# A change to a kernel

A Trainium2 kernel in raw Bass. Each change is traced through the code before it is run; then its result is given, and at the end why.

## The inputs

From the reference program:

~~~python
D_MODEL = 1024
BATCH = 1
SEQ = 512
DEPTH = 1
DILATED_GROUPS = ((128, 1), (512, 4), (2048, 16))
N_ATT_GROUPS = 3
ATT_HEADS_PER_GROUP = 4
ATT_HEAD_DIM = 128
ATT_WIDTH = N_ATT_GROUPS * ATT_HEADS_PER_GROUP * ATT_HEAD_DIM
ATT_OUT_WIDTH = ATT_HEADS_PER_GROUP * ATT_HEAD_DIM
ATT_Q_BLOCK = 128
ROPE_THETA = 500000.0
ROPE_DIMS = ATT_HEAD_DIM // 4
MLSTM_HEADS = 4
MLSTM_WIDTH = D_MODEL
MLSTM_HEAD_DIM = MLSTM_WIDTH // MLSTM_HEADS
MLSTM_CHUNK = 64
CONV_WIDTH = 4
D_FF = ((8 * D_MODEL // 3 + 127) // 128) * 128
RMS_EPS = 1e-6
COL_SIZES = (ATT_WIDTH, ATT_WIDTH, ATT_WIDTH, 2 * MLSTM_WIDTH, MLSTM_WIDTH, MLSTM_WIDTH,
             MLSTM_HEADS, MLSTM_HEADS, D_MODEL, D_MODEL)
IN_WIDTH = 3 * ATT_WIDTH + 4 * MLSTM_WIDTH + 2 * MLSTM_HEADS + 2 * D_MODEL
DEPTH_2 = 2
N_MIXERS = 2
N_HEADS = 16
HEAD_DIM = 64
N_KV_HEADS = 4
GROUP = N_HEADS // N_KV_HEADS
IDX_HEADS = 8
IDX_DIM = 64
TOPK_MAX = 256
Q_BLOCK = 128
ROPE_THETA_2 = 10000.0
CONV_WIDTH_2 = 3
def setup_inputs(seed=0):
    out = dict(first_inputs(seed))
    for name, value in second_inputs(seed + 1).items():
        if name != "x":
            out[name + "_2"] = value
    return out
def setup_inputs(seed=0):
    import zlib
    import numpy as np
    out = dict(_drawn_inputs(seed))
    spreads = {}
    factors = {'conv_b': 8.0,
     'mlstm_i_bias': 64.0,
     'ffn2_post_g': 3.201,
     'norm1_g_2': 6.359,
     'norm2_g_2': 8.0,
     'attn_q_norm_g_2': 8.0,
     'attn_k_norm_g_2': 8.0,
     'idx_k_ln_g_2': 8.0,
     'idx_k_ln_b_2': 8.0}
    for name, (base, spread) in spreads.items():
        noise = np.random.default_rng([zlib.crc32(name.encode()), seed]).standard_normal(out[name].shape)
        drawn = base * np.exp(spread * noise) if base else spread * noise
        out[name] = __import__('jax').numpy.asarray(drawn.astype(out[name].dtype))
    for name, factor in factors.items():
        out[name] = (out[name] * factor).astype(out[name].dtype)
    return out
~~~

## The kernel

This version passes the check below. Parts that the changes do not touch are left out, as marked.

~~~python
from contextlib import ExitStack
import numpy as np
import concourse.bass as bass
from concourse import mybir
F32 = mybir.dt.float32
F32R = mybir.dt.float32r
BF16 = mybir.dt.bfloat16
I32 = mybir.dt.int32
ALU = mybir.AluOpType
ACT = mybir.ActivationFunctionType
AX = mybir.AxisListType
P = 128
# ... lines 13 to 16 left out
FK = FF // P
EPS = 1e-6
NEG = -3.0e38
MASKED = -1.0e30
NRAW = 4
NSPL = 3
# ... lines 23 to 32 left out
STAGES = [
# ... lines 34 to 41 left out
for _stage in STAGES:
    _c0 = sum(n for _, n in SIZES)
# ... lines 44 to 48 left out
def constants():
# ... lines 50 to 55 left out
    near, last = np.where(d >= 0, 0.0, MASKED), np.where(d <= 0, 0.0, MASKED)
    by4, by16 = near, np.where((d >= 0) & (d % 4 == 0), 0.0, MASKED)
    fm[:, 0:3 * T] = np.concatenate([near, np.full_like(near, MASKED)] + 3 * [last, near] + 2 * [by4, by16], axis=1)
# ... lines 59 to 80 left out
class Tally:
# ... lines 82 to 85 left out
    def tick(self, sem, *event, n=1):
        self.count[sem] += n
        if event:
            self.mark(sem, *event)
        return self.sems[sem], n
    def mark(self, sem, *event):
        assert event not in self.value, event
        self.value[event] = (sem, self.count[sem])
    def at(self, *event):
        return ("pe", 1) if self.known is None else self.known[event]
# ... lines 96 to 100 left out
    def wait_ge(self, sem, value):
        if self.made.get(sem, 0) < value:
            self.made[sem] = value
            self.engine.wait_ge(self.sems[sem], value)
class Blank:
    def put(self, *a, **k):
        return self
    then_inc = wait_ge = dma_start = matmul = transpose = activation = put
    tensor_tensor = tensor_scalar = scalar_tensor_tensor = tensor_copy = reciprocal = tensor_reduce = put
    tensor_tensor_scan = max = match_replace = memset = put
class Behind:
# ... lines 112 to 120 left out
            if next(g, self) is self:
                self.work.remove(g)
    def finish(self):
        while self.work:
            self.step()
    def bank(self):
        while True:
            for b in self.order:
                if not self.busy[b]:
                    self.busy[b] = True
                    self.order.remove(b)
                    self.order.append(b)
                    return b
            yield
# ... lines 135 to 143 stand in the diff
    return range(2 * i, min(2 * i + 2, PAIRED))
def quarter(A, f, half, column):
    w = A["ffn_w_down_2"][f - 2].rearrange("(j b p) n -> p j b n", b=2, p=P)
    return w[:, :, half, 512 * column:512 * column + 512]
def sum_of(A, f, k):
    return A["sums"][f - 2][k].rearrange("(j p) n -> p j n", p=P)
def factor(A, f, mul, i):
    ap = sum_of(A, f, SUMS[mul]) if mul in SUMS else quarter(A, f, *PLAIN[mul])
    return ap[:, 2 * i:2 * i + len(steps_of(i)), :]
def weight_chunks(A):
    out, ring, users = [], [0], {}
    def put(pieces, nk, n, slot=None, after=None):
        if slot is None:
            slot = ring[0] % NSPL
            ring[0] += 1
            after = users.get(slot)
            users[slot] = len(out)
        out.append((pieces, nk, n, slot, after))
    def cols(w, c0, n=P, r0=0, nk=DK):
        put([(0, w[r0:r0 + nk * P, c0:c0 + n])], nk, n)
    def second(w, nk, where):
        for half in range(2):
            for e in range(nk // 2):
                tail = e - (nk // 2 - 4) if half and e >= nk // 2 - 4 else None
                pieces = [(0, w[2 * e * P:2 * (e + 1) * P, half * 512:(half + 1) * 512])]
                if tail is None:
                    put(pieces, 2, 512)
                elif tail == 0:
                    after = len(out) - 4 if nk > 8 else len(out) - 5
                    put(pieces, 2, 512, (where, 0), after)
                else:
                    put(pieces, 2, 512, (where, tail), after)
    def swiglu(wg, wu, wd):
        for n in range(FK):
            cols(wg, n * P)
            cols(wu, n * P)
        if wd is not None:
            second(wd, FK, "F")
    def by_products(f):
        first = len(out)
# ... lines 184 to 190 stand in the diff
    w = A["w_in"][0]
    put([(0, w[:, 8704:8736]), (32, w[:, 8708:8740])], DK, 64)
    for hd in range(4):
        for g in range(3):
            for base in (0, 1536, 3072):
                cols(w, base + (4 * g + hd) * P)
    for hd in range(4):
        for which in range(2):
            for c in range(2):
                cols(w, 4608 + (which * 8 + hd * 2 + c) * P)
        for base in (6656, 7680):
            for c in range(2):
                cols(w, base + hd * 256 + c * P)
    for n in range(DK):
# ... lines 205 to 209 left out
    second(A["w_out"][0], DK, "W")
# ... lines 211 to 217 left out
    second(A["attn_w_out_2"][0], DK, "D")
# ... lines 219 to 224 left out
    second(A["conv_w_out_2"][0], DK, "K")
# ... lines 226 to 229 left out
    0, 66, 135, 151, 167, 175, 241, 258, 266, 352, 376, 384, 470)
ON_POOL = range(DSA + 5, DOUT + 2)
FLUSH = (list(range(F1 + 8, F1 + 40, 7)) + list(range(MIX + 6, BR1 + 1, 7)) + [BR1 + 9, BR2 + 2, BR2 + 9]
         + list(range(F2 + 3, F2 + 40, 7)))
ANGLES, SINES = F2 + 30, F2 + 42
NORMED = {1: 4.0, 2: 1.0, 3: 4.0}
GATED = {4: (0, 0), 5: (0, 1), 6: (1, 0), 7: (1, 1)}
SHIFTED = {3: (0, 0), 4: (0, 1), 5: (1, 0), 6: (1, 1)}
def raw_part(m, j):
    _, nk, n, _, _ = m["plan"][j]
    return m["RAWD"][:, j % NRAW, 0:nk, :] if n == 512 else m["RAW"][:, j % NRAW, 0:nk, 0:n]
def weight_part(m, part, j):
    _, nk, n, slot, _ = m["plan"][j]
    if n != 512:
# ... lines 244 to 249 stand in the diff
def left(m, mul):
    U8, HX = m["U8R"], m["HX"]
    return {2: (U8[:, 3], U8[:, A21]), 6: (U8[:, 0], U8[:, S2]), 5: (HX[:, 0], U8[:, A11]), 1: (HX[:, 1], U8[:, S3]),
            4: (U8[:, 2], U8[:, S1]), 3: (U8[:, 3], U8[:, A12]), 7: (U8[:, 4], U8[:, 5])}[mul]
def left_ready(f, mul, j):
    if mul in (2, 6):
# ... lines 256 to 262 stand in the diff
    return ap.rearrange("p (b t) -> p b t", b=2)
def modulation(layer, c):
    row = {1: 0, 2: 1, 4: 2, 5: 3}.get(c // 2)
    return c % 2, None if row is None else 4 * layer + row
def vec(m, name, k=0):
    c = COL[name] + k
    return m["VT"][:, c:c + 1]
def shift_column(m, r, k):
    layer, j = SHIFTED[r]
    c = 48 * layer + 24 * j + k
    return m["MOD"][:, c:c + 1]
SMALL = dict(near=(0, 8), far=(8, 16), spread=(16, 48), moved=(48, 56), least=(56, 60), part=(60, 68), sum=(68, 72),
             back=(72, 76))
# ... lines 276 to 307 left out
def tensor_program(pe, t, m):
    w, at, tick, behind = Waits(pe, t.sems), t.at, t.tick, Behind()
    PS, C, TS, SETS = m["PS"], m["C"], m["TS"], m["SETS"]
# ... lines 311 to 317 left out
    def flush_due(i):
        if i in FLUSH:
            behind.work.append(ada_flush(FLUSH.index(i)))
    def ada_flush(a):
# ... lines 322 to 324 left out
        w.wait_ge(*at("ada sum", a))
# ... lines 326 to 338 left out
    def fm(x, b):
# ... lines 340 to 343 left out
        nk, wh, wl = plan[i][1], weight_part(m, "WH", i), weight_part(m, "WL", i)
        w.wait_ge(*at("lo", i))
        clear(b)
        for k in range(nk):
# ... lines 348 to 351 left out
            if k < nk - 1:
# ... lines 353 to 369 left out
    def head(r, banks):
        i0 = at_i["chunk"]
        at_i["chunk"] += len(banks)
        def part(c, t0, nt):
            i, n, b, cols = i0 + c, plan[i0 + c][2], banks[c], slice(t0 * P, (t0 + nt) * P)
            wh, wl = weight_part(m, "WH", i), weight_part(m, "WL", i)
# ... lines 376 to 389 left out
        for half in range(2):
            for c in range(len(banks)):
                if r == 0 and half == 0 and c == 0:
                    part(c, 0, 1)
                    part(c, 1, 1)
                else:
                    part(c, 2 * half, 2)
# ... lines 397 to 400 left out
    def down(r, x, nk):
        hi, lo, name = x
        n, i0 = nk // 2, at_i["chunk"]
        at_i["chunk"] += nk
        behind.finish()
        def piece(e, tb, half):
            i, ts = i0 + half * n + e, slice(tb * P, (tb + 1) * P)
            b, wh, wl = tb + 4 * half, weight_part(m, "WH", i), weight_part(m, "WL", i)
            w.wait_ge(*at("lo", i))
            if e == 0:
                clear(b)
            if name == ("O",):
                w.wait_ge(*at("o", tb, 0))
                w.wait_ge(*at("o", tb, 1))
            for j in range(2):
                k = 2 * e + j
                if name != ("O",):
                    w.wait_ge(*at(*name, k))
                pe.matmul(PS[:, b, :], hi[:, k, ts], wh[:, j, :], start=k == 0, stop=False)
                pe.matmul(PS[:, b, :], lo[:, k, ts], wh[:, j, :], start=False, stop=False)
                ins = pe.matmul(PS[:, b, :], hi[:, k, ts], wl[:, j, :], start=False, stop=k == nk - 1)
            return ins
        for half in range(2):
            for e in range(n - 4 * half):
                for tb in range(4):
                    ins = piece(e, tb, half)
# ... lines 427 to 430 left out
            if half == 0:
                t.mark("pe", "mm", i0 + n - 1)
        for tb in range(4):
            for e in range(n - 4, n):
                ins = piece(e, tb, 1)
# ... lines 436 to 443 left out
        t.mark("pe", "mm", i0 + 2 * n - 1)
# ... lines 445 to 449 left out
    def down_by_products(r, f):
        i0 = at_i["chunk"]
        at_i["chunk"] += len(LOADED)
        behind.finish()
        def piece(mul, i, rows):
            c = i0 + LOADED.index((mul, i))
            hi, lo = left(m, mul)
            wh, wl = weight_part(m, "WH", c), weight_part(m, "WL", c)
            w.wait_ge(*at("lo", c))
            for row in rows:
                b = BANK[mul] + row
                if i == 0 and mul in (2, 6, 5, 1):
                    clear(b)
                elif i == 0:
                    w.wait_ge(*at({4: "second", 3: "sum", 7: "difference"}[mul], r, row))
                for e, j in enumerate(steps_of(i)):
                    ts = slice(row * P, row * P + P)
                    w.wait_ge(*at(*left_ready(f, mul, j)))
                    pe.matmul(PS[:, b, :], hi[:, j, ts], wh[:, e, :], start=j == 0 and mul not in (4, 3), stop=False,
                              skip_group_check=True)
                    pe.matmul(PS[:, b, :], lo[:, j, ts], wh[:, e, :], start=False, stop=False, skip_group_check=True)
                    ins = pe.matmul(PS[:, b, :], hi[:, j, ts], wl[:, e, :], start=False, stop=j == PAIRED - 1,
                                    skip_group_check=True)
            if rows[-1] == 1:
                ins.then_inc(*tick("pe", "mm", c))
                if i == 5:
# ... lines 476 to 483 stand in the diff
            piece(7, i, (0,))
            if r < 7 and i in (3, 5):
                turn(r, i // 4)
        for i in range(2, 6):
            piece(7, i, (1,))
        for b in range(8):
            free.pop(b, None)
        for tb in range(2):
            for h in range(2):
                free[tb + 4 * h] = ("H", r, tb, h)
    def turn_vectors(g):
        c0, n = SIZES[g]
        w.wait_ge(*at("vs", g))
# ... lines 497 to 565 left out
    def attention(hd, s, tok):
# ... lines 567 to 578 left out
        ins.then_inc(*tick("pe", "s near", hd))
        free[2] = free[3] = ("sm near", hd)
# ... lines 581 to 607 left out
        for tb in range(4):
            ins = pe.matmul(PS[:, b, 4 * tb:4 * tb + 4], m["MOVE"][:, tb * P:(tb + 1) * P], small(m, "part")[:, 0:4],
# ... lines 610 to 616 left out
        for n, turn in enumerate(TURNS):
            b = yield from behind.bank()
            w.wait_ge(*at("pr far" if n < 2 else "pr near", hd))
# ... lines 620 to 739 left out
    xs = [TS[:, 0, :], TS[:, 1, :], m["ADA"][:, 0, :], m["ADA"][:, 1, :]]
# ... lines 741 to 900 left out
    def early():
# ... lines 902 to 904 left out
        for n in range(EARLY + 2):
            if n > 1:
                values(n - 2)
            if 0 < n <= EARLY:
# ... lines 909 to 914 left out
                for e in range(2):
                    t.mark("pe", "turned p", n - 1, e)
# ... lines 917 to 946 left out
    for n in range(EARLY, 38):
        if EARLY <= n - 3 < 32:
            values(n - 3)
        if n in OUT_AT:
            out_turned(BLOCKS[OUT_AT.index(n)])
# ... lines 952 to 964 left out
def scalar_program(a, t, m):
    w, at, tick, here, behind = Waits(a, t.sems), t.at, t.tick, t.here, Behind()
    PS, C, TS, SETS, NB, Y = m["PS"], m["C"], m["TS"], m["SETS"], m["NB"], m["Y"]
# ... lines 968 to 970 left out
    def act(out, of, func, *event, **k):
        return a.activation(out, of, func, **k).then_inc(*tick("act", *event))
# ... lines 973 to 988 left out
    def highs(upto):
        while at_i["split"] <= min(upto, CHUNKS - 1):
# ... lines 991 to 997 left out
            act(weight_part(m, "WH", j), raw_part(m, j), ACT.Copy, "hi", j)
# ... lines 999 to 1030 left out
    def high_turned(r, tb):
        ts = slice(tb * P, (tb + 1) * P)
        for h in range(2):
            w.wait_ge(*at("tr", r, tb, h))
            ps = PS[:, tb + 4 * h, :].rearrange("p (k t) -> p k t", t=P)
            if r and r not in SHIFTED:
                act(HH[:, 4 * h:4 * h + 4, ts], ps, ACT.Copy, "H", r, tb, h, "hi")
                continue
            for j in range(4):
# ... lines 1040 to 1042 left out
                else:
                    act(HH[:, k, ts], ps[:, j, :], ACT.Copy, *event, scale=vec(m, "ffn1_pre_g", k))
    def down(r, nk):
        n, i0 = nk // 2, at_i["chunk"]
        at_i["chunk"] += nk
# ... lines 1048 to 1062 left out
        highs(i0 + nk + 2)
# ... lines 1064 to 1080 left out
    def ffn(f, r):
        head()
        base = (F1, F2, F3, F4)[f]
        for n in range(FK):
# ... lines 1085 to 1092 left out
            if f < 2:
                w.wait_ge(*at("p", f, n))
                act(m["UH"][:, n, :], TS[:, 2 + n % 2, :], ACT.Copy, "U", f, "hi", n)
            elif n % 2:
                w.wait_ge(*at("sums", f, n // 2))
                act(m["U8R"][:, 0:4:3, n // 2, :], m["U8"][:, S2:A21 + 1, n // 2, :], ACT.Copy, "U", f, "hi", n // 2)
# ... lines 1099 to 1102 left out
    def down_by_products(r, f):
        i0 = at_i["chunk"]
        at_i["chunk"] += len(LOADED)
        behind.finish()
        U8, U8R = m["U8"], m["U8R"]
        def upto(mul, i):
            highs(i0 + LOADED.index((mul, i)))
        def near(i):
            w.wait_ge(*at("mm", i0 - 1))
            act(m["HX"][:, :, pair(i), :], U8[:, A11:S3 + 1, pair(i), :], ACT.Copy, "near", f, "hi", i)
        def later(i):
            w.wait_ge(*at("mm", i0 + LOADED.index((2, i))))
            act(U8R[:, 2:4, pair(i), :], U8[:, S1:A12 + 1, pair(i), :], ACT.Copy, "later", f, "hi", i)
        def last(i):
# ... lines 1117 to 1151 stand in the diff
            return
        square_x(r, 0)
        square_x(r, 1)
        highs(i0 + len(LOADED) + 1)
        high_turned(r, 0)
        highs(i0 + len(LOADED) + 2)
        high_turned(r, 1)
        square_x(r, 2)
        square_x(r, 3)
        high_turned(r, 2)
        high_turned(r, 3)
    w.wait_ge(*at("c"))
    a.activation(col(24), eps, ACT.Sqrt).then_inc(*tick("act"))
    square_x(0, 0)
# ... lines 1166 to 1211 left out
    def to_tokens(i, dst, tok):
        b = yield from behind.bank()
        w.wait_ge(*at("tt", i))
        act(dst, PS[:, b, :], ACT.Copy, "tok", i)
# ... lines 1216 to 1221 left out
    def att_project(hd, s, tok):
        for g in range(3):
            for which in range(3):
# ... lines 1225 to 1235 left out
                if g == 0:
                    act(dst, PS[:, b, :], ACT.Copy, "ev", i)
                else:
                    act(dst.rearrange("p (a u) -> p a u", a=4), by_remainder(PS[:, b, :]), ACT.Copy, "ev", i)
                behind.work.append((rope_first if which < 2 else to_tokens)(i, dst, tok))
    def attention(hd, s, tok):
        while len(tok) < 9:
            yield
        near, far = small(m, "near"), small(m, "far")
        yield from behind.to(1)
        yield from behind.to(1)
        w.wait_ge(*at("mx near", hd))
        for tb in range(4):
            pr = weighed(m, tb)[:, 0:256 if tb else P]
            act(pr, pr, ACT.Exp, *(("ex near", hd) if tb == 3 else ()), bias=near[:, tb:tb + 1], accum_out=near[:, 4 + tb:5 + tb])
# ... lines 1251 to 1260 left out
        part = small(m, "part")
        w.wait_ge(*at("part in", hd))
        act(part, part, ACT.Exp, "part", hd)
# ... lines 1264 to 1267 left out
        for n, turn in enumerate(TURNS):
# ... lines 1269 to 1273 left out
            act(TS[:, n, 0:c], PS[:, b, 0:c], ACT.Copy, "pt read", hd, n)
# ... lines 1275 to 1280 left out
        act(m["ATH"][:, hd, :], PS[:, 7, :], ACT.Copy, "at hi", hd)
# ... lines 1282 to 1289 left out
    def ml_project(hd, s, tok):
        for c in range(4):
# ... lines 1292 to 1296 left out
            act(raw_tile(m, len(raws)), PS[:, b, :], ACT.Copy, "ev", i)
            raws.append(i)
            behind.work.append(conv(s, i, SETS[:, s, c, :], tok))
        for c in range(2):
# ... lines 1301 to 1303 left out
            act(dst, PS[:, b, :], ACT.Copy, "ev", i)
# ... lines 1305 to 1310 left out
    def mlstm(hd, s, tok):
# ... lines 1312 to 1340 left out
        act(TS[:, 2, :], PS[:, b, :], ACT.Copy, "mrs", hd)
        behind.leave(b)
        yield
        for c in range(2):
# ... lines 1345 to 1347 left out
            act(m["MLH"][:, 2 * hd + c, :], ml[c], ACT.Copy, "ML", "hi", 2 * hd + c)
# ... lines 1349 to 1361 left out
    first = [SETS[:, 0, 8, :], m["FG"][:, 0:T], m["FG"][:, T:2 * T]]
    for n in range(DK):
# ... lines 1364 to 1367 left out
        act(first[n % 3], PS[:, b, :], ACT.Sigmoid, "ev", i)
        fm(), side_bank()
    behind.finish()
    for n in range(DK):
# ... lines 1372 to 1379 left out
        act(m["MGH"][:, n, :], TS[:, n % 4, :], ACT.Copy, "MG", "hi", n)
# ... lines 1381 to 1384 left out
    xs = [TS[:, 0, :], TS[:, 1, :], m["ADA"][:, 0, :], m["ADA"][:, 1, :]]
# ... lines 1386 to 1437 left out
    def indexer():
        while not {("qi", 0), ("qi", 1), ("qi", 2), ("qi", 3), "wi", "ki2"} <= known:
            yield
        rel, last = 0, None
        for tb in BLOCKS[1:]:
            W = (tb + 1) * P
            for hh in range(9):
                if hh < 8:
                    b = take_s()
                    w.wait_ge(*at("is", tb, hh))
                    if rel > 1:
                        w.wait_ge(*at("idx", tb if hh > 1 else last, (hh - 2) % 8))
# ... lines 1450 to 1453 left out
            last = tb
    def q_tile(c, j, i, b):
# ... lines 1456 to 1458 left out
        t.mark("act", "ev", i)
        yield
        yield from rope(j, ("q", c))
    def k_tile(c, j, i, b):
# ... lines 1463 to 1465 left out
        t.mark("act", "ev", i)
# ... lines 1467 to 1478 left out
        for e in range(2):
            src = m["KT"][64 * e:64 * e + 64, c, :]
            w.wait_ge(*at("roped", "k", c))
            act(m["KD"][0:64, 2 * c + e, :], src, ACT.Copy)
            act(m["KD"][64:128, 2 * c + e, :], src, ACT.Copy, "kd", 2 * c + e)
    def v_tile(c, j):
        b = yield from behind.bank()
        w.wait_ge(*at("v t", c))
        act(m["VV"][:, :, c * P:(c + 1) * P], PS[:, b, :].rearrange("p (t n) -> p t n", t=4), ACT.Copy, "vv", c)
        behind.leave(b)
        held[j] = False
    def copied(i, b, key, turned, n=P, scale=1.0):
        j = take_x(turned)
        w.wait_ge(*at("mm", i))
        act(xs[j][0:n], PS[0:n, b, :], ACT.Copy, "copied", *key, scale=scale)
# ... lines 1494 to 1505 left out
    def turned(p):
        W = (pairs[p][0] + 1) * P
        for e in range(2):
# ... lines 1509 to 1511 left out
            act(prob_part(m, p, e)[1], PS[:, 5 + e, 0:W], ACT.Copy, "prob read", p, e)
    def out_turned(tb):
        for h in range(2):
            w.wait_ge(*at("out turned", tb, h))
            act(m["OH"][:, 4 * h:4 * h + 4, tb * P:(tb + 1) * P],
                PS[:, OB[tb % 2][h], :].rearrange("p (k t) -> p k t", t=P), ACT.Copy, "o hi", tb, h)
    def early():
# ... lines 1519 to 1523 left out
        for n in range(EARLY + 2):
            if 0 < n <= EARLY:
                b = yield from behind.bank()
                w.wait_ge(*at("turned p", n - 1))
                act(m["PTE"][:, 2 * n - 2:2 * n, :], PS[:, b, 0:2 * P].rearrange("p (e t) -> p e t", e=2), ACT.Copy,
                    "prob read", n - 1, 1)
                t.mark("act", "prob read", n - 1, 0)
# ... lines 1531 to 1537 left out
    w.wait_ge(*at("ada sum", 23))
    w.wait_ge(*at("ada read", 23))
    j = copied(DSA, 4, ("ki",), ("roped", "ki"), 72)
    t.mark("act", "ev", DSA)
    first_qi = copied(DSA + 1, 0, ("qi", 0), ("roped", "qi", 0))
    t.mark("act", "ev", DSA + 1)
    act(m["IDB"][:, :], C[:, C_ID:C_ID + P], ACT.Copy, "ident", scale=-MASKED)
    behind.work.append(index_key(j))
    for c in range(4):
        if c:
            i, b = (fm(), side_bank()) if c > 1 else (DSA + 2, 1)
            j = copied(i, b, ("qi", c), ("roped", "qi", c))
            t.mark("act", "ev", i)
# ... lines 1551 to 1554 left out
    for c in range(2):
        i, b = fm(), side_bank()
        j = copied(i, b, ("v", c), ("vv", c))
        t.mark("act", "ev", i)
# ... lines 1559 to 1571 left out
    for n in range(EARLY, 38):
        if EARLY <= n - 2 < 32:
            turned(n - 2)
        if n in OUT_AT:
            out_turned(BLOCKS[OUT_AT.index(n)])
# ... lines 1577 to 1582 left out
    for n in range(DK):
# ... lines 1584 to 1588 left out
        act(TS[:, n % 2, :], PS[:, (0, 3)[n % 2], :], ACT.Copy, "ev", CONV + 3 * n)
        w.wait_ge(*at("y out", n))
        act(m["CVH"][:, n, :], TS[:, 2 + n % 2, :], ACT.Copy, "CV", "hi", n)
    down(6, DK)
    ffn(3, 6)
def vector_program(v, t, m):
    w, at, tick, here, behind = Waits(v, t.sems), t.at, t.tick, t.here, Behind()
    PS, C, TS, SETS, NB, Y, GP, GN = (m[n] for n in ("PS", "C", "TS", "SETS", "NB", "Y", "GP", "GN"))
# ... lines 1597 to 1599 left out
    def tt(out, x, y, op, *event):
        return v.tensor_tensor(out, x, y, op).then_inc(*tick("dve", *event))
# ... lines 1602 to 1611 left out
    def done():
        w.wait_ge(*here("dve"))
    def flush_due(i):
        if i in FLUSH:
            behind.work.append(ada_flush(FLUSH.index(i)))
# ... lines 1617 to 1630 left out
    def lows(upto):
        while at_i["split"] <= min(upto, CHUNKS - 1):
# ... lines 1633 to 1637 left out
            tt(weight_part(m, "WL", j), raw_part(m, j), weight_part(m, "WH", j).bitcast(F32), ALU.subtract, "lo", j)
# ... lines 1639 to 1655 left out
    def low_part(out, of, hi, source, *event):
        w.wait_ge(*at(*source))
        tt(out, of, hi.bitcast(F32), ALU.subtract, *event)
# ... lines 1659 to 1662 left out
    def tiles(r):
        T0, T1, GA = m["T0"], m["T1t"], m["GA"]
        if r in GATED:
            w.wait_ge(*at("gp", r))
            w.wait_ge(*at("t0", r))
            tt(GP[:, :, :], GP[:, :, :], T0[:, :, :], ALU.add)
        if r in SHIFTED:
            w.wait_ge(*at("gn", r))
            w.wait_ge(*at("t1", r))
            w.wait_ge(*at("ga", r))
            stt(GN[:, :, :], GN[:, :, :], 1.0, T1[:, :, :], ALU.add, ALU.add)
            done()
            tt(GN[:, :, :], GN[:, :, :], GA[:, :, :], ALU.mult)
    def first_half(r):
        tiles(r)
        w.wait_ge(*at("gp", r))
# ... lines 1679 to 1714 left out
    def low_turned(r, tb):
        ts_ = slice(tb * P, (tb + 1) * P)
        for h in range(2):
            w.wait_ge(*at("H", r, tb, h, "hi"))
            ps = PS[:, tb + 4 * h, :].rearrange("p (k t) -> p k t", t=P)
            if r and r not in SHIFTED:
                tt(HL[:, 4 * h:4 * h + 4, ts_], ps, HH[:, 4 * h:4 * h + 4, ts_].bitcast(F32), ALU.subtract, "H", r, tb, h)
                continue
            for j in range(4):
                k, event = 4 * h + j, ("H", r, tb, h) if j == 3 else ()
                hi = HH[:, k, ts_].bitcast(F32)
                if r:
                    stt(HL[:, k, ts_], ps[:, j, :], shift_column(m, r, k), hi, ALU.add, ALU.subtract, *event)
                else:
                    stt(HL[:, k, ts_], ps[:, j, :], vec(m, "ffn1_pre_g", k), hi, ALU.mult, ALU.subtract, *event)
    def down(r, nk):
        n, i0 = nk // 2, at_i["chunk"]
        at_i["chunk"] += nk
# ... lines 1733 to 1743 left out
        lows(i0 + nk + 2)
# ... lines 1745 to 1759 left out
    def angles():
# ... lines 1761 to 1771 left out
        ts1(kr, kr, ROUND, ALU.subtract)
# ... lines 1773 to 1793 left out
    def ffn(f, r, between=None):
        head()
        base = (F1, F2, F3, F4)[f]
        for n in range(FK):
# ... lines 1798 to 1803 left out
            if f > 1:
                j, out = n // 2, U8[:, S1:A12 + 1, n // 2, :] if n % 2 else U8[:, A21:A11 + 1:2, n // 2, :]
                tt(out, two_halves(s), two_halves(PS[:, bu, :]), ALU.mult, "p", f, n)
                t.mark("dve", "ev", base + 2 * n + 1)
                if n % 2:
                    done()
                    tt(U8[:, S2, j, :], U8[:, S1, j, :], U8[:, A12, j, :], ALU.subtract)
                    tt(U8[:, S1, j, :], U8[:, S1, j, :], U8[:, A21, j, :], ALU.subtract)
                    done()
                    tt(U8[:, S3, j, :], U8[:, A12, j, :], U8[:, S1, j, :], ALU.subtract, "sums", f, j)
                    low_part(U8R[:, S2:A21 + 1, j, :], U8[:, S2:A21 + 1, j, :], U8R[:, 0:4:3, j, :], ("U", f, "hi", j), "U", f, j)
# ... lines 1815 to 1818 left out
            t.mark("dve", "ev", base + 2 * n + 1)
# ... lines 1820 to 1826 left out
    U8, U8R, E = m["U8"], m["U8R"], m["ADA"]
    def down_by_products(r, f):
        i0 = at_i["chunk"]
        at_i["chunk"] += len(LOADED)
        behind.finish()
        def upto(mul, i):
            lows(i0 + LOADED.index((mul, i)))
        def near(i):
            w.wait_ge(*at("fourth", f, i))
            low_part(U8R[:, A11:S3 + 1, pair(i), :], U8[:, A11:S3 + 1, pair(i), :], m["HX"][:, :, pair(i), :],
                     ("near", f, "hi", i), "near", f, i)
        def later(i):
            low_part(U8R[:, S1:A12 + 1, pair(i), :], U8[:, S1:A12 + 1, pair(i), :], U8R[:, 2:4, pair(i), :],
                     ("later", f, "hi", i), "later", f, i)
        def scaled(b, h):
# ... lines 1842 to 1900 stand in the diff
        done()
        for row in range(2):
            onto(row, 1, 6 + row, "x", r, row)
        for row in range(2):
            onto(2 + row, 1, 6 + row, "part", r, 2 + row, 1)
        lows(i0 + len(LOADED) - 1)
        def seventh(row):
            w.wait_ge(*at("product", r, 7, row))
            scaled(2 + row, 0)
            done()
            onto(2 + row, 0, 2 + row, "x", r, 2 + row)
        if r == 7:
            seventh(0)
# ... lines 1914 to 1917 left out
        lows(i0 + len(LOADED) + 0)
        low_turned(r, 0)
        lows(i0 + len(LOADED) + 1)
        low_turned(r, 1)
        seventh(0)
        lows(i0 + len(LOADED) + 2)
# ... lines 1924 to 1944 left out
    def later_vectors():
        c0, c1 = SIZES[1][0], sum(SIZES[3])
# ... lines 1947 to 1950 left out
    def gates():
# ... lines 1952 to 1959 left out
        stt(lf, xf, 0.0, nz, ALU.min, ALU.subtract)
# ... lines 1961 to 1967 left out
        tt(ig, ig, cb, ALU.subtract, "av")
# ... lines 1969 to 2011 left out
    def attention(hd, s, tok):
        while len(tok) < 9:
            yield
        near, far, spread = small(m, "near"), small(m, "far"), small(m, "spread")
        moved, part, lowest = small(m, "moved"), small(m, "part"), small(m, "least")
        PR, OF4 = m["PR"], C[:, C_OF4:C_OF4 + 4]
        yield from behind.to(1)
        w.wait_ge(*at("s near", hd))
# ... lines 2020 to 2022 left out
        stt(PR[:, 0:2, :], PS[:, 2:4, :], SCALE, m["FMT"][:, 0:2 * T].rearrange("p (g t) -> p g t", g=2), ALU.mult, ALU.add,
            "sm near", hd)
        done()
        v.tensor_reduce(near[:, 0:4], PR[:, 0:2, :].rearrange("p g (h t) -> p (g h) t", h=2), AX.X, ALU.max,
                        negate=True).then_inc(*tick("dve", "mx near", hd))
# ... lines 2028 to 2035 left out
        w.wait_ge(*at("ex near", hd))
        tt(spread.rearrange("p (t x a) -> p t x a", t=4, x=2),
           near.rearrange("p (x t) -> p t x", x=2).unsqueeze(3).to_broadcast([P, 4, 2, 4]),
# ... lines 2039 to 2049 left out
        tt(part[:, 0:4], lowest, moved[:, 0:4], ALU.subtract)
        tt(part[:, 4:8], lowest, far[:, 0:4], ALU.subtract, "part in", hd)
        yield from behind.to(1)
        total_ = small(m, "sum")
        w.wait_ge(*at("part", hd))
        tt(moved[:, 0:4], part[:, 0:4], moved[:, 4:8], ALU.mult)
        tt(total_, part[:, 4:8], far[:, 4:8], ALU.mult)
# ... lines 2057 to 2061 left out
        tt(part[:, 0:4], part[:, 0:4], total_, ALU.mult)
        tt(part[:, 4:8], part[:, 4:8], total_, ALU.mult, "parts", hd)
        done()
        for n in range(4):
            pr = weighed(m, 4 + n)
            ts1(pr, pr, part[:, 4 + n:5 + n], ALU.mult, *(("pr far", hd) if n == 3 else ()))
# ... lines 2068 to 2078 left out
        for tb in range(4):
            pr = weighed(m, tb)[:, 0:256 if tb else P]
            ts1(pr, pr, back[:, tb:tb + 1], ALU.mult, *(("pr near", hd) if tb == 3 else ()))
# ... lines 2082 to 2089 left out
        t.mark("dve", "AT", hd)
# ... lines 2091 to 2102 left out
        for which in range(2):
# ... lines 2104 to 2110 left out
    def mlstm(hd, s, tok):
# ... lines 2112 to 2117 left out
        for sb in range(4):
            c = sb * 4 + hd
            ts(TS[:, sb, sb * P:T], PS[:, b, sb * P:T], AVT[:, c:c + 1], 0.0, ALU.subtract, ALU.max, "gap", hd, sb)
# ... lines 2121 to 2190 left out
    first = [SETS[:, 0, 8, :], m["FG"][:, 0:T], m["FG"][:, T:2 * T]]
    for n in range(DK):
# ... lines 2193 to 2196 left out
        tt(T1[:, n, :], first[n % 3], PS[:, b, :], ALU.mult, "ev", i2)
# ... lines 2198 to 2215 left out
    xs = [TS[:, 0, :], TS[:, 1, :], m["ADA"][:, 0, :], m["ADA"][:, 1, :]]
# ... lines 2217 to 2307 left out
    def choose():
        for tb in BLOCKS[1:]:
# ... lines 2310 to 2332 left out
            stt(MASK[:, tb, 0:W], gt, 1.0, eq, ALU.subtract, ALU.add, "mask", tb)
# ... lines 2334 to 2388 left out
    def by_tokens(tb):
        l = SM[:, 16 * (tb % 2):16 * (tb % 2) + 16]
        place = BLOCKS.index(tb)
        w.wait_ge(*at("values", PAIRS.index((tb, 7)), 1))
# ... lines 2393 to 2448 left out
    for n in range(EARLY, 38):
        if n + 1 in OUT_AT:
            by_tokens(BLOCKS[OUT_AT.index(n + 1)])
        if n - 1 in OUT_AT:
            out_low(BLOCKS[OUT_AT.index(n - 1)])
# ... lines 2454 to 2462 left out
    for n in range(DK):
# ... lines 2464 to 2481 left out
        t.mark("dve", "ev", i + 2)
# ... lines 2483 to 2485 left out
def pool_program(g, t, m):
    w, at, tick, here, behind = Waits(g, t.sems), t.at, t.tick, t.here, Behind()
    TS, A, VS, ADA, ASUM, CA = m["TS"], m["A"], m["VS"], m["ADA"], m["ASUM"], m["CA"]
    at_i = dict(loaded=0)
    def tt(out, x, y, op, *event):
        return g.tensor_tensor(out, x, y, op).then_inc(*tick("pool", *event))
    def ts1(out, x, s1, op0, *event):
        return g.tensor_scalar(out, x, s1, None, op0).then_inc(*tick("pool", *event))
    def load_ada(i):
        if i == at_i["loaded"] < 192:
# ... lines 2496 to 2499 left out
            g.dma_start(ADA[:, i % 2, :], A["ada_w_2"][i // 96][k * P:(k + 1) * P, c * 512:(c + 1) * 512]).then_inc(
                *tick(f"ada{i % 2}", "ada in", i, n=16))
    def ada_sums(first, last):
        for a in range(first, last):
            for k in range(8):
                i = 8 * a + k
                src = ADA[:, i % 2, :]
# ... lines 2507 to 2520 left out
            t.mark("pool", "ada sum", a)
# ... lines 2522 to 2526 left out
    for s in range(1, 4):
        row = 0
        for j, (name, n) in enumerate(STAGES[s]):
            last = ("vs", s) if j == len(STAGES[s]) - 1 else ()
            if n == 1:
                g.dma_start(VS[row:row + 1, s, 0:64], A[name]).then_inc(*tick(f"vs{s}", n=16))
                g.dma_start(VS[row:row + 1, s, 64:128], A[name]).then_inc(*tick(f"vs{s}", *last, n=16))
            else:
                g.dma_start(VS[row:row + n, s, :], rows(A[name])).then_inc(*tick(f"vs{s}", *last, n=16))
# ... lines 2536 to 2551 left out
    xs = [TS[:, 0, :], TS[:, 1, :], ADA[:, 0, :], ADA[:, 1, :]]
    ring, held = dict(x=0), [False] * 4
    known = set()
    at_i.update(chunk=DSA + 3, split=DSA + 5, slow=False)
    plan = m["plan"]
    def lows(upto):
        while at_i["split"] <= upto:
            j = at_i["split"]
            at_i["split"] += 1
            if j in ON_POOL:
                w.wait_ge(*at("hi", j))
                tt(weight_part(m, "WL", j), raw_part(m, j), weight_part(m, "WH", j).bitcast(F32), ALU.subtract, "lo", j)
# ... lines 2564 to 2649 left out
    U8, E, X, GP = m["U8"], m["ADA"], m["X"], m["GP"]
    def down_by_products(r, f):
        first = {2: F3, 3: F4}[f] + 2 * FK
        w.wait_ge(*at("mm", first - 1))
        w.wait_ge(*at("U", f, PAIRED - 1))
        for i in range(6):
            if i == 5:
                w.wait_ge(*at("mm", first + LOADED.index((6, 0))))
            tt(fourth_sum(m, i), U8[:, A11, pair(i), :], U8[:, S3, pair(i), :], ALU.subtract, "fourth", f, i)
        for i in range(6):
            w.wait_ge(*at("last", f, "hi", i))
            w.wait_ge(*at("mm", first + LOADED.index((1, i))))
            tt(m["U8R"][:, S3, pair(i), :], fourth_sum(m, i), m["U8R"][:, A11, pair(i), :].bitcast(F32), ALU.subtract,
               "last", f, i)
        for row in range(2):
            w.wait_ge(*at("with six", r, row))
            tt(E[:, row, :], E[:, row, :], GP[:, 0, :], ALU.mult)
            w.wait_ge(*here("pool"))
            half = X[:, 2 + row, 0:512]
            tt(half, half, E[:, row, :], ALU.add, "ahead", r, row)
# ... lines 2670 to 2675 left out
        g.dma_start(sum_of(A, f, k), ap, accum_op=ALU.add).then_inc(*tick(f"made{k // 3}", "made", f, k, *event, n=16))
# ... lines 2677 to 2696 left out
def sync_program(sp, t, m):
    w, at, tick = Waits(sp, t.sems), t.at, t.tick
    A, VS, RAW, plan = m["A"], m["VS"], m["RAW"], m["plan"]
    def load(j):
        pieces, nk, n, _, _ = plan[j]
        if j >= NRAW:
            w.wait_ge(*at("lo", j - NRAW))
        for f, first in ((2, F3 + 2 * FK), (3, F4 + 2 * FK)):
            if 0 <= j - first < len(LOADED) and LOADED[j - first][0] in SUMS:
                w.wait_ge(*at("made", f, SUMS[LOADED[j - first][0]]))
        for e, (c0, ap) in enumerate(pieces):
            k = ap.shape[1]
            out = raw_part(m, j) if n == 512 else RAW[:, j % NRAW, 0:nk, c0:c0 + k]
# ... lines 2710 to 2713 left out
    def tiles(r):
        if r in NORMED:
            all_tokens("gp", r, m["GP"], A[{1: "ffn1_post_g", 2: "mix_post_g", 3: "ffn2_post_g"}[r]])
        else:
            layer, j = GATED[r]
            c = (2 + 3 * j) * D
            if j == 0:
                w.wait_ge(*at("row", 12 * layer + 5))
            else:
                w.wait_ge(*at("row", 12 * layer + 11))
            all_tokens("gp", r, m["GP"], m["rows"][4 * layer + 2 * j + 1:4 * layer + 2 * j + 2, :])
            all_tokens("t0", r, m["T0"], A["ada_b_2"][layer:layer + 1, c:c + D])
        if r in SHIFTED:
            layer, j = SHIFTED[r]
            c = (1 + 3 * j) * D
            if j == 0:
                w.wait_ge(*at("row", 12 * layer + 3))
            else:
                w.wait_ge(*at("row", 12 * layer + 9))
            w.wait_ge(*at("ada sum", 23))
            all_tokens("gn", r, m["GN"], m["rows"][4 * layer + 2 * j:4 * layer + 2 * j + 1, :])
            all_tokens("t1", r, m["T1t"], A["ada_b_2"][layer:layer + 1, c:c + D])
            all_tokens("ga", r, m["GA"], A[("norm1_g_2", "norm2_g_2")[j]][layer:layer + 1, :])
        elif r in NORMED:
            all_tokens("gn", r, m["GN"], A[{1: "mix_pre_g", 2: "ffn2_pre_g"}[r]])
# ... lines 2739 to 2748 left out
    for j in range(3, CHUNKS):
        load(j)
        if j == F1 + 20:
            tiles(1)
        if j == BR2 + 8:
            w.wait_ge(*at("ML", 7))
            tiles(2)
        if j == F2 + 49:
# ... lines 2757 to 2759 left out
            tiles(3)
        if j == DOUT + 3:
            w.wait_ge(*at("mask", BLOCKS[3]))
            tiles(4)
        if j == F3 + 49:
            w.wait_ge(*at("y", 4, 3, 1))
            w.wait_ge(*at("U", 2, PAIRED - 1))
            tiles(5)
        if j == COUT + 4:
            w.wait_ge(*at("y", 5, 3, 1))
            w.wait_ge(*at("CV", DK - 1))
            tiles(6)
        if j == F4 + 49:
            w.wait_ge(*at("y", 6, 3, 1))
            w.wait_ge(*at("U", 3, PAIRED - 1))
            tiles(7)
    def store(event, tb, h, *last):
        w.wait_ge(*at(*event))
        sp.dma_start(m["out"][0, tb * P:(tb + 1) * P, h * 512:(h + 1) * 512],
                     m["X"][:, tb, h * 512:(h + 1) * 512]).then_inc(*tick("out", *last, n=16))
    for tb in range(2):
        store(("part", 7, tb, 0), tb, 0)
    for tb in range(2):
        store(("x", 7, tb), tb, 1)
    for tb in range(2, 4):
        store(("part", 7, tb, 1), tb, 1)
# ... lines 2786 to 2788 left out
def build(nc, A, out, cst, cs_tab, fm_tab):
    with ExitStack() as ctx:
        base = 16512
        top = [base]
        def at(name, shape, dt, off):
            return nc.alloc_sbuf_tensor_at(name, shape, dt, offset=off)
# ... lines 2795 to 2811 left out
        def over(name, shape, dt, off):
            mem[name] = at(name, shape, dt, uo + off)
# ... lines 2814 to 2832 left out
        over("MK", [P, 4, T], BF16, 38912)
        over("IDB", [P, P], BF16, 43008)
        over("WI", [P, 32], F32, 47104)
        over("RQ", [P, 64], F32, 47232)
        over("OH", [P, 8, T], F32R, 51584)
        over("OL", [P, 8, T], F32R, 67968)
        over("KT", [P, 2, T], F32, 51584)
        over("SC1", [P, 2 * P], F32, 43264)
        over("SC2", [P, 3 * P], F32, 44288)
        over("SC3", [P, 4 * P], F32, 47488)
        over("SCW", [P, T], F32, 49536)
        over("PRE", [P, 8, P], F32, 67968)
        over("PTE", [P, 8, P], F32, 72064)
# ... lines 2846 to 2853 stand in the diff
        over("CVL", [P, 8, T], F32R, 16384)
        for name, hi, lo in (("F", 0, 45056), ("W", 16384, 32768), ("D", 0, 16384), ("K", 32768, 49152)):
            over("WH" + name, [P, 4, 2, 512], F32R, hi)
            over("WL" + name, [P, 4, 2, 512], F32R, lo)
        mem["RAWD"] = at("RAWD", [P, NRAW, 2, 512], F32, top[0])
        mem["RAW"] = new("RAW", [P, NRAW, DK, P])
        for name in ("WH", "WL"):
            mem[name + "r"] = at(name + "r", [P, NSPL, 2, 512], F32R, top[0])
            mem[name] = new(name, [P, NSPL, DK, P], F32R)
        mem["C"] = new("C", [P, C_N])
        for name, slot in (("T0", 0), ("T1t", 2), ("GP", 4), ("GN", 6)):
            mem[name] = at(name, [P, 2, 512], F32, top[0] + 2048 * slot)
        mem["Y"] = at("Y", [P, 2, 2, 512], F32, top[0])
# ... lines 2867 to 2869 left out
        mem["ADA"] = new("ADA", [P, 2, 512])
# ... lines 2871 to 2881 left out
        mem["PS"] = ctx.enter_context(nc.psum_tensor("PS", [P, 8, 512], F32))
        mem["rows"] = nc.dram_tensor("mod_rows", (8, D), F32, kind="Internal").ap()
        A = dict(A, sums=[[nc.dram_tensor(f"sum{f}{k}", (PAIRED * P, 512), F32, kind="Internal").ap() for k in range(4)]
# ... lines 2885 to 2888 left out
        names = ["pe", "act", "dve", "pool", "c", "c2", "x0", "x1", "x2", "x3", "vs0", "vs1", "vs2", "vs3", "ib", "cs", "fm", "move", "pos", "out",
                 "ada0", "ada1", "made0", "made1", "rot0", "rot1", "row", "gp", "gn", "t0", "t1", "ga"] + [f"raw{i}" for i in range(NRAW)]
# ... lines 2891 to 2935 left out
~~~

## The check

Each version is built for the chip and then run in the instruction-level simulator with its race detector on. The run must end, and the outputs must be finite and agree with the reference within bounds. A version can fail by a data race, a semaphore race, a deadlock, NaN or inf, wrong values, a read of memory that it has not written, or a refusal by the build. The simulator fills memory that was never written with NaN and refuses most reads of bytes that still belong to an earlier tile.

## Change 1, to the kernel above

~~~diff
--- before.py
+++ after.py
@@ -135,9 +135,11 @@
     def leave(self, b):
         self.busy[b] = False
 PAIRED = FK // 2
-LOADED = ([(mul, i) for i in range(4) for mul in (2, 6, 5, 1)] + [(mul, i) for mul in (2, 5, 1, 6) for i in (4, 5)]
-          + [(4, i) for i in range(6)] + [(3, i) for i in range(6)] + [(7, i) for i in (2, 3, 4, 5, 0, 1)])
-KEPT = [(7, i) for i in range(2, 6)]
+LOADED = [(2, 0), (6, 0), (2, 1), (6, 1), (5, 0), (1, 0), (2, 2), (6, 2), (5, 1), (1, 1), (2, 3), (6, 3),
+          (5, 2), (1, 2), (2, 4), (6, 4), (5, 3), (1, 3), (2, 5), (6, 5), (5, 4), (5, 5), (7, 2), (1, 4), (1, 5), (7, 3),
+          (4, 0), (4, 1), (4, 2), (4, 3), (4, 4), (4, 5),
+          (3, 0), (3, 1), (7, 4), (3, 2), (3, 3), (7, 5), (3, 4), (3, 5), (7, 0), (7, 1)]
+KEPT = {(7, 2): (6, 5), (7, 3): (6, 5), (7, 4): (4, 5), (7, 5): (4, 5)}
 SUMS = {2: 0, 1: 1, 6: 2, 7: 3}
 PLAIN = {5: (0, 1), 3: (1, 1), 4: (1, 0)}
 def steps_of(i):
@@ -184,7 +186,7 @@
         for mul, i in LOADED:
             nk = len(steps_of(i))
             if (mul, i) in KEPT:
-                put([(0, factor(A, f, mul, i))], nk, 512, ("S", KEPT.index((mul, i))), first + LOADED.index((4, 5)))
+                put([(0, factor(A, f, mul, i))], nk, 512, ("S", i - 2), first + LOADED.index(KEPT[mul, i]))
             else:
                 put([(0, factor(A, f, mul, i))], nk, 512)
     swiglu(A["ffn1_w_gate"][0], A["ffn1_w_up"][0], A["ffn1_w_down"][0])
@@ -244,6 +246,8 @@
         return m[part][:, slot, 0:nk, 0:n]
     if slot in range(NSPL):
         return m[part + "r"][:, slot, 0:nk, :]
+    if slot[0] == "S":
+        return m["KEPT"][:, slot[1], ("WH", "WL").index(part), 0:nk, :]
     return m[part + slot[0]][:, slot[1], 0:nk, :]
 S2, A21, A11, S3, S1, A12 = 1, 2, 4, 5, 6, 7
 BANK = {2: 0, 4: 0, 1: 2, 7: 2, 6: 4, 5: 6, 3: 6}
@@ -256,7 +260,7 @@
         return "U", f, j
     return {5: "near", 1: "near", 4: "later", 3: "later", 7: "last"}[mul], f, j // 2
 def fourth_sum(m, i):
-    return m["U8"][:, 0, 0:1, :] if i == 5 else m["S4"][:, 2 * i:2 * i + 2, :]
+    return m["TS"][:, 8:9, 0:256] if i == 5 else m["S4"][:, 2 * i:2 * i + 2, :]
 def pair(i):
     return slice(2 * i, 2 * i + len(steps_of(i)))
 def two_halves(ap):
@@ -476,8 +480,9 @@
                     t.mark("pe", "product", r, mul, 1)
             elif i == 5:
                 ins.then_inc(*tick("pe", "product", r, mul, rows[-1]))
-        for mul, i in LOADED[:-6]:
-            piece(mul, i, (0, 1))
+        for mul, i in LOADED:
+            if mul != 7:
+                piece(mul, i, (0, 1))
         for i in (0, 1):
             piece(7, i, (0, 1))
         for i in range(2, 6):
@@ -1117,35 +1122,51 @@
             w.wait_ge(*at("fourth", f, i))
             w.wait_ge(*at("mm", i0 + LOADED.index((5, i))))
             act(U8R[:, 4, pair(i), :], fourth_sum(m, i), ACT.Copy, "last", f, "hi", i)
-        upto(6, 0)
+        def second():
+            w.wait_ge(*at("tiles", r))
+            w.wait_ge(*at("product", r, 2, 1))
+            for row in range(2):
+                act(m["ADA"][:, row, :], PS[:, row, :], ACT.Copy, "second", r, row)
+        upto(2, 1)
         near(0)
+        near(1)
+        upto(6, 1)
+        near(2)
+        upto(5, 0)
+        near(3)
         upto(1, 0)
-        for i in range(1, 4):
-            upto(6, i)
-            near(i)
-            upto(5, i)
-            later(i - 1)
-            upto(1, i)
+        near(4)
+        upto(2, 2)
+        near(5)
+        upto(6, 2)
+        later(0)
+        upto(5, 1)
+        last(0)
+        upto(1, 1)
+        later(1)
+        upto(2, 3)
+        later(2)
+        upto(6, 3)
+        last(1)
         upto(2, 4)
-        near(4)
+        later(3)
+        upto(6, 4)
+        last(2)
         upto(2, 5)
-        near(5)
-        later(3)
-        upto(5, 5)
         later(4)
+        upto(5, 4)
+        last(3)
+        upto(7, 2)
+        later(5)
         upto(1, 4)
-        w.wait_ge(*at("tiles", r))
-        w.wait_ge(*at("product", r, 2, 1))
-        for row in range(2):
-            act(m["ADA"][:, row, :], PS[:, row, :], ACT.Copy, "second", r, row)
-        upto(1, 5)
-        later(5)
+        second()
+        upto(4, 0)
+        last(4)
+        upto(4, 1)
+        last(5)
+        upto(4, 2)
         a.activation(col(24), eps, ACT.Sqrt).then_inc(*tick("act"))
-        upto(6, 5)
-        for i in range(6):
-            upto(4, i)
-            last(i)
-        upto(3, 5)
+        upto(7, 1)
         w.wait_ge(*at("last", f, 5))
         highs(i0 + len(LOADED) + 0)
         if r == 7:
@@ -1842,59 +1863,76 @@
             return tt(PS[:, b, :], PS[:, b, :], GP[:, h, :], ALU.mult)
         def onto(tb, h, b, *event):
             tt(half_x(tb, h), half_x(tb, h), PS[:, b, :], ALU.add, *event)
-        upto(6, 0)
+        def fifth_added():
+            w.wait_ge(*at("product", r, 5, 1))
+            for row in range(2):
+                w.wait_ge(*at("second", r, row))
+                tt(E[:, row, :], E[:, row, :], PS[:, 6 + row, :], ALU.add, "sum", r, row)
+        def taken_from_first():
+            w.wait_ge(*at("product", r, 1, 1))
+            done()
+            for row in range(2):
+                tt(E[:, row, :], PS[:, 2 + row, :], E[:, row, :], ALU.subtract, "difference", r, row)
+        def onto_sixth():
+            w.wait_ge(*at("gp", r))
+            w.wait_ge(*at("product", r, 6, 1))
+            done()
+            for row in range(2):
+                tt(PS[:, 4 + row, :], PS[:, 4 + row, :], E[:, row, :], ALU.add, "with six", r, row)
+        upto(2, 1)
         near(0)
-        upto(1, 0)
-        for i in range(1, 4):
-            upto(6, i)
-            near(i)
-            upto(5, i)
-            later(i - 1)
-            upto(1, i)
-            if i == 1:
-                tiles(r)
-                t.mark("dve", "tiles", r)
+        upto(6, 1)
+        near(1)
+        upto(5, 0)
+        tiles(r)
+        t.mark("dve", "tiles", r)
+        upto(2, 2)
+        near(2)
+        upto(5, 1)
+        later(0)
+        upto(1, 1)
+        near(3)
+        upto(2, 3)
+        later(1)
+        upto(5, 2)
+        later(2)
+        upto(1, 2)
+        near(4)
         upto(2, 4)
-        near(4)
-        upto(2, 5)
         near(5)
+        upto(6, 4)
         later(3)
-        upto(5, 5)
+        upto(6, 5)
         later(4)
-        upto(1, 5)
+        upto(7, 2)
         later(5)
-        w.wait_ge(*at("product", r, 5, 1))
-        for row in range(2):
-            w.wait_ge(*at("second", r, row))
-            tt(E[:, row, :], E[:, row, :], PS[:, 6 + row, :], ALU.add, "sum", r, row)
-        upto(6, 5)
-        w.wait_ge(*at("product", r, 1, 1))
-        done()
-        for row in range(2):
-            tt(E[:, row, :], PS[:, 2 + row, :], E[:, row, :], ALU.subtract, "difference", r, row)
-        upto(4, 1)
-        w.wait_ge(*at("gp", r))
-        w.wait_ge(*at("product", r, 6, 1))
-        done()
-        for row in range(2):
-            tt(PS[:, 4 + row, :], PS[:, 4 + row, :], E[:, row, :], ALU.add, "with six", r, row)
+        upto(4, 0)
+        fifth_added()
+        upto(4, 2)
+        taken_from_first()
+        upto(4, 3)
+        onto_sixth()
+        upto(4, 4)
         done()
         for row in range(2):
             scaled(4 + row, 1)
+        upto(4, 5)
         done()
         for row in range(2):
             onto(row, 1, 4 + row)
-        upto(3, 2)
+        upto(3, 1)
         w.wait_ge(*at("product", r, 4, 1))
         for row in range(2):
             scaled(row, 0)
+        upto(3, 3)
         done()
         for row in range(2):
             onto(row, 0, row, "part", r, row, 0)
+        upto(3, 4)
         for row in range(2):
             w.wait_ge(*at("ahead", r, row))
             onto(2 + row, 0, row)
-        upto(7, 0)
+        upto(7, 1)
         w.wait_ge(*at("product", r, 3, 1))
         for row in range(2):
             scaled(6 + row, 1)
@@ -2846,8 +2884,7 @@
         over("S2", [P, T], F32, 84352)
         over("U8", [P, 8, PAIRED, 256], F32, 0)
         over("U8R", [P, 8, PAIRED, 256], F32R, 0)
-        over("WHS", [P, 4, 2, 512], F32R, 0)
-        over("WLS", [P, 4, 2, 512], F32R, 16384)
+        over("KEPT", [P, 4, 2, 2, 512], F32R, 0)
         mem["HX"] = at("HX", [P, 2, PAIRED, 256], F32R, ho)
         mem["S4"] = at("S4", [P, 10, 256], F32, ho + 2 * 4 * PAIRED * 256)
         over("CVH", [P, 8, T], F32R, 0)
~~~

### Trace

1. The diff, in its order.
- `LOADED` is reordered, and `KEPT` becomes a map from each kept (7, i) to the chunk whose matmuls must end first.
- `by_products` gives those chunks slot ("S", i - 2) and the new `after`.
- `weight_part` reads one `KEPT` buffer. It replaces `WHS`/`WLS`.
- `fourth_sum(m, 5)` moves from `U8` slot 0 to `TS[:, 8:9, 0:256]`.
- The PE loop skips mul 7.
- The ACT and DVE orders of `near`, `later`, `last`, `second`, `tiles` and the PSUM arithmetic change (banks 0 to 7, ADA).
- `over("KEPT", [P, 4, 2, 2, 512], F32R, 0)`.

2. Completeness of `LOADED`. With D_FF = 2816, FK = 22 and PAIRED = 11, so each factor has i = 0..5 and i = 5 holds one step. Numbered: 0 (2,0), 1 (6,0), 4 (5,0), 5 (1,0), 8 (5,1), 18 (2,5), 19 (6,5), 21 (5,5), 22 (7,2), 24 (1,5), 25 (7,3), 26 to 31 (4,0..5), 32 and 33 (3,0),(3,1), 34 (7,4), 37 (7,5), 39 (3,5), 40 (7,0), 41 (7,1). That is 42 entries, each pair once. Within every factor outside 7, i ascends, so the step j == 0 (with `start` for mul 2, 6, 5 and 1) comes first and `stop` last. PE takes 7 as 0, 1, then 2..5, also ascending.

3. Do kept weights overwrite live operands? A `U8` slot is 11 * 1024 = 11264 bytes. A KEPT entry is 8192 bytes: high at +0, low at +4096.
- Entry 0 is 0..8192 and entry 1 is 8192..16384: `U8` slot 0 wholly and slot 1 steps 0..4. Those are `left` of mul 6. The `after` is (6,5), the last mul 6 chunk.
- Entry 2 is 16384..24576: slot 1 steps 5..10 and slot 2 steps 0 and 1. Entry 3 is 24576..32768, slot 2 steps 2..9. Slot 2 is the high part of mul 4, and `after` is (4,5).
- Mul 3 reads slot 3, from 33792, untouched.
DVE's `later(i)` also reads slot 2, but PE's (4,i) waits on "later", so mm(4,5) covers it. Total 32768 bytes, as much as WHS plus WLS. No live byte is hit.

4. Why `fourth_sum` moved: the old place, slot 0 step 0, is now covered by entry 0 at chunk 22 while `last(5)` still needs it. The new view is [P, 1, 256], matching `pair(5)`. Pool may read and write SBUF, and Pool writes it before ACT's `last(5)` (waits "fourth") and before its own later read. Whether TS has a ninth row and who last used it stands in left-out lines. The printed f > 1 code in this phase touches no TS row 8, and Pool starts only after `U` of step 10.

5. Lookup of the weights: for ("S", k), `slot in range(NSPL)` is false for a tuple, then `slot[0] == "S"` selects it. `("WH", "WL").index(part)` gives 0 or 1. Both engines and PE use this function, so the writer and reader share bytes. F32R writes of the high part and the `bitcast(F32)` read keep their form.

6. Is there a wait cycle? The ring has three slots and kept chunks do not advance it, so hi(c) needs the mm of the third ring chunk back. First trips: ACT does highs(2), near 0 and 1. hi3 needs mm0, hi4 mm1, hi5 mm2, hi6 mm3. DVE does lows(2), near 0, lows(3), near 1, lows(4). mm4 needs near 0 and lo4: present.

7. DVE then runs `tiles(r)` earlier, after lows(4). Could SP be stuck behind it? SP issues tiles at j = F3 + 49, which is chunk 5. `load` of chunk 5 waits lo 1, which is done. The printed waits there ("y" of the earlier round, "U" of PAIRED-1) are past. It closes for F4 + 49 too.

8. Middle: ACT `last(0)` needs mm4, `later(2)` mm6, hi11 mm8 (near 1, done), `last(1)` mm8. hi12 to hi14 need mm9 to mm11, whose lows reach 12 on DVE before near 4. hi15 needs mm12 (near 2, done). hi18 needs mm15, with lo15 done before DVE's `later(3)`. hi19 needs mm16 (near 3). hi22 needs mm19, and lows(19) precedes DVE `later(4)`. ACT `later(5)` needs mm18. hi23's third ring chunk back is 19. `second()` needs product 2 = mm18 and tiles. hi24 needs mm20 (near 4), hi26 mm21 (near 5). All feed forward.

9. End: DVE lows(26) needs hi26, which follows `second` and precedes `last(4)`; then `fifth_added` needs mm21 and "second". lows(28) needs hi27 (mm23) and hi28 (mm24). `taken_from_first` needs mm24, `onto_sixth` mm19. hi34 and hi37 need mm31, which needs lo31 and `later(5)`; lows(31) precedes. mm32 needs "sum": given. hi41 needs mm38, and lows(38) runs before the "ahead" wait. Pool's "ahead" needs "with six" and its six `last` steps, mm24 at latest. mm40 needs "difference", given long before. No cycle.

10. Sum loads: SP now waits "made" for sum 3 at chunk 22 rather than near the end. The printed Pool `down_by_products` has no `made` step; the calls are in left-out lines, so nothing printed puts them behind this wait.

11. U8 hazards under new order. ACT `near(i)` only writes HX and waits mm of i0-1. DVE's `near(i)` overwrites slots 4 and 5 after "fourth" and the high copy. ACT `last(i)` writes slot 4 after mm(5,i), which itself waited DVE near. `later(i)` waits mm(2,i), the last reader of slots 2 and 3 for that pair. Pool's slot 5 write waits mm(1,i). Each write keeps its wait.

12. PSUM and same-engine reads. Bank 0/1: mul 4 waits "second", while DVE scales only after product 4. Bank 6/7: mul 3 waits "sum". Bank 2/3: mul 7 waits "difference". Bank 4/5: DVE writes after product 6. The Trainium skill says a same-engine read after write on VectorE is not made safe by its drain. `taken_from_first` and `onto_sixth` each call `done()` before reading E, another stands after `upto(4, 4)` before `scaled`, another before `onto`, and one after `upto(3, 3)` before banks 0/1 are read. The bank-collision rule of the PSUM page is met by these same waits.

13. ADA: ACT `second` still waits "tiles", so any GA bytes sharing it are consumed; Pool changes E only after "with six". The final `w.wait_ge(*at("last", f, 5))` on ACT remains.

14. Weighing: operands, order, banks and bytes close. The riskiest new access is Pool's write of `TS[:, 8:9, 0:256]`, closed on the printed side by the wait on "U" step 10 and by "fourth"; next, KEPT entries 0 and 1 over slots 0 and 1, closed by `after` (6,5). The forecast is a pass.

Verdict before the run: it passes the check (chance of passing: 80 in 100).

### Result

The version passed the check. It also gave the right result on a Trainium2 chip.

## Why change 1 passed

A near version failed with a data race:

~~~text
RaceCondition: Single-core race (core 0)
READ(PS) without proper synchronization with prior op WRITE(PS) which is DVE instruction #1470, but this READ is only synchronized with DVE instructions through #1469.
Prior Instruction I-8268 : DVE TensorTensor wait:S[s_dve]>=1469 out=[dt.float32@PS_set+2048:[[4096, 128], [1, 512]]] in=[dt.float32@PS_set+2048:[[4096, 128], [1, 512]], dt.float32@ADA_119_set:[[1024, 128], [1, 512]]] op=AluOpType.add  update:S[s_dve]++1
[cut]
~~~

From that version to this one:

~~~diff
--- before.py
+++ after.py
@@ -1914,7 +1914,9 @@
         onto_sixth()
         upto(4, 4)
+        done()
         for row in range(2):
             scaled(4 + row, 1)
         upto(4, 5)
+        done()
         for row in range(2):
             onto(row, 1, 4 + row)
@@ -1924,4 +1926,5 @@
             scaled(row, 0)
         upto(3, 3)
+        done()
         for row in range(2):
             onto(row, 0, row, "part", r, row, 0)
~~~

The easiest break was the VectorE arithmetic, which now runs in helper functions spread between `upto` calls. `onto_sixth()` writes `PS[:, 4 + row, :]`; `scaled(4 + row, 1)` then reads and rewrites those banks, and `onto(row, 1, 4 + row)` reads them again. Each step follows the last on the same engine. `upto(4, 4)` and `upto(4, 5)` wait on ACT's "hi" events, which do not show that VectorE's own writes have finished. The `done()` after each of them does, through `w.wait_ge(*here("dve"))`.

The near version lacked these. Its message shows an add of PS and ADA into PS+2048 elements. At 512 elements a bank that is bank 4, so the write is the row 0 add of `onto_sixth`, VectorE #1470. The next reader was covered only through #1469. The message as printed does not name the reader; by the code it is very likely `scaled(4, 1)`. The second `done()` of the hunk guards `onto` in the same way; its absence alone is not run.

The kernel before the change had a `done()` at both places.

The trace in hindsight. Step 12 decided it: it placed a `done()` before the dependent VectorE reads that it names, including "another stands after `upto(4, 4)` before `scaled`". Step 14 ranked the `TS[:, 8:9, 0:256]` write as the riskiest access, while the near run broke on the bank 4 chain. The chunk numbers, the ring distances behind hi22 to hi28 and the KEPT byte ranges recount as given. Steps 4 and 10 rested on left-out lines: the size and earlier users of TS, and the calls that produce "made". The pass settles both for the simulator, and the chip's right result shows no harm in that run.

To carry over. When VectorE steps are moved into helpers between waits on other engines, check that each step reading what an earlier VectorE step wrote still has, after that write, a wait or an explicit drain that shows the write has finished, such as the `done()` on VectorE's own semaphore here.
